# A change to a kernel

A Trainium2 kernel in Tile for eight cores. Each change is traced through the code before it is run; then its result is given, and at the end why.

## The inputs

From the reference program:

~~~python
D_MODEL = 1024
BATCH = 1
SEQ = 512
DEPTH = 1
CHUNK = 64
SSD_DIM = D_MODEL
SSD_HEAD_DIM = 64
SSD_HEADS = SSD_DIM // SSD_HEAD_DIM
SSD_NGROUPS = 2
SSD_STATE = 128
SSD_CONV = 4
POOL_DIM = D_MODEL
POOL_WINDOWS = (2, 4, 8, 16)
POOL_GROUPS = len(POOL_WINDOWS)
POOL_GROUP_DIM = POOL_DIM // POOL_GROUPS
MIX_DIM = SSD_DIM + POOL_DIM
CONV_DIM = SSD_DIM + 2 * SSD_NGROUPS * SSD_STATE
IN_DIM = SSD_DIM + CONV_DIM + SSD_HEADS + POOL_DIM
D_FF = 2816
NORM_EPS = 1e-6
kernel_name = "hybrid_ssd_pool_macaron_block"
_drawn_inputs = setup_float32
def setup_float32(seed: int = 0) -> dict:
    key = jax.random.key(0)
    ks = jax.random.split(key, 24)
    f32 = jnp.float32
    def nrm(k, shape, scale):
        return jax.random.normal(k, shape, f32) * scale
    def gain(k, shape):
        return 1.0 + 0.05 * jax.random.normal(k, shape, f32)
    L = DEPTH
    dt0 = jnp.exp(jax.random.uniform(ks[9], (L, SSD_HEADS), f32) * (math.log(0.1) - math.log(1e-3)) + math.log(1e-3))
    dt_bias = dt0 + jnp.log(-jnp.expm1(-dt0))
    return {
        "x": jax.random.normal(ks[0], (BATCH, SEQ, D_MODEL), f32),
        "ffn1_norm": gain(ks[1], (L, D_MODEL)),
        "ffn1_w_gate": nrm(ks[2], (L, D_MODEL, D_FF), D_MODEL ** -0.5),
        "ffn1_w_up": nrm(ks[3], (L, D_MODEL, D_FF), D_MODEL ** -0.5),
        "ffn1_w_down": nrm(ks[4], (L, D_FF, D_MODEL), D_FF ** -0.5),
        "mix_norm": gain(ks[5], (L, D_MODEL)),
        "w_in": nrm(ks[6], (L, D_MODEL, IN_DIM), D_MODEL ** -0.5),
        "conv_w": nrm(ks[7], (L, SSD_CONV, CONV_DIM), SSD_CONV ** -0.5),
        "conv_b": nrm(ks[8], (L, CONV_DIM), 0.02),
        "dt_bias": dt_bias,
        "a_log": jnp.log(jax.random.uniform(ks[10], (L, SSD_HEADS), f32, 1.0, 16.0)),
        "d_skip": gain(ks[11], (L, SSD_HEADS)),
        "ssd_norm": gain(ks[12], (L, SSD_DIM)),
        "pool_w": nrm(ks[13], (L, POOL_GROUPS, POOL_GROUP_DIM, POOL_GROUP_DIM), POOL_GROUP_DIM ** -0.5),
        "pool_scale": gain(ks[14], (L, POOL_DIM)),
        "w_out": nrm(ks[15], (L, MIX_DIM, D_MODEL), MIX_DIM ** -0.5),
        "ffn2_norm": gain(ks[16], (L, D_MODEL)),
        "ffn2_w_gate": nrm(ks[17], (L, D_MODEL, D_FF), D_MODEL ** -0.5),
        "ffn2_w_up": nrm(ks[18], (L, D_MODEL, D_FF), D_MODEL ** -0.5),
        "ffn2_w_down": nrm(ks[19], (L, D_FF, D_MODEL), D_FF ** -0.5),
        "final_norm": gain(ks[20], (D_MODEL,)),
    }
def setup_float32(seed=0):
    import zlib
    import numpy as np
    out = dict(_drawn_inputs(seed))
    spreads = {}
    factors = {'conv_b': 4.047, 'ffn2_norm': 3.817}
    for name, (base, spread) in spreads.items():
        noise = np.random.default_rng([zlib.crc32(name.encode()), seed]).standard_normal(out[name].shape)
        drawn = base * np.exp(spread * noise) if base else spread * noise
        out[name] = __import__('jax').numpy.asarray(drawn.astype(out[name].dtype))
    for name, factor in factors.items():
        out[name] = (out[name] * factor).astype(out[name].dtype)
    return out
def setup_inputs():
    return {k: jnp.asarray(v).astype(jnp.bfloat16) for k, v in setup_float32(0).items()}
~~~

## The kernel

This version passes the check below.

~~~python
import numpy as np
import ml_dtypes
import concourse.bass as bass
from concourse import mybir
AF = mybir.ActivationFunctionType
ALU = mybir.AluOpType
AX = mybir.AxisListType
BF = mybir.dt.bfloat16
F32 = mybir.dt.float32
GROUPS = [list(range(8))]
NH = 2
S = 512
D = 1024
TH = S // NH
T = TH // 8
Q = 128 // T
DW = D // Q
KQ = DW // 128
NT = TH // 128
NB = TH // 64
FF = 352
FT = [(0, 128), (128, 128), (256, 96)]
EPS = 1e-6
def input_shard_spec():
    ax = ("core_a", "core_b", "hbm")
    return {
        "ffn1_w_gate": (None, None, ax),
        "ffn1_w_up": (None, None, ax),
        "ffn1_w_down": (None, ax, None),
        "ffn2_w_gate": (None, None, ax),
        "ffn2_w_up": (None, None, ax),
        "ffn2_w_down": (None, ax, None),
        "dt_bias": (None, ax),
        "a_log": (None, ax),
        "d_skip": (None, ax),
    }
def _consts():
    p = np.arange(128)
    ident = (p[:, None] == p[None, :]).astype(np.float32)
    sel0 = 0.25 * ((p[:, None] % 16) == np.arange(16)[None, :])
    pair = (p[:, None] % T) == (p[None, :] % T)
    mask = np.where(p[None, :] >= p[:, None], 0.0, -1e30)
    tri = p[None, :] >= p[:, None]
    rest = np.concatenate([sel0, pair, mask, tri], axis=1)
    bands = np.zeros((4, 128, 272), np.float32)
    for g, w in enumerate((2, 4, 8, 16)):
        d = p[None, :] - p[:, None]
        inwin = (d >= 0) & (d < w)
        bands[g, :, 0:128] = inwin / np.minimum(p + 1, w)[None, :] - ident
        bands[g, :, 128:256] = inwin / w - ident
        tp = np.arange(16)
        dp = tp[None, :] + 128 - p[:, None]
        bands[g, :, 256:272] = (dp < w) / w
    b = ml_dtypes.bfloat16
    return ident.astype(b), rest.astype(b), bands.astype(b)
def kernel(tc, ins, outs):
    nc = tc.nc
    id_np, rest_np, bands_np = _consts()
    c_id = nc.inline_tensor(id_np, "c_id")
    c_rest = nc.inline_tensor(rest_np, "c_rest")
    c_bands = nc.inline_tensor(bands_np, "c_bands")
    out = outs[0]
    x = ins["x"][0]
    with (
        tc.sbuf_pool(name="w", bufs=1) as wp,
        tc.sbuf_pool(name="work", bufs=2) as kp,
        tc.psum_pool(name="mm", bufs=4) as pm,
        tc.psum_pool(name="sm", bufs=2) as psm,
        tc.psum_pool(name="pxp", bufs=1) as pxp,
        tc.psum_pool(name="pyp", bufs=1) as pyp_,
    ):
        def W(shape, dt, name, tag=None):
            return wp.tile(shape, dt, name=name, tag=tag or name)
        def K(shape, dt, tag, bufs=2):
            return kp.tile(shape, dt, name=tag, tag=tag, bufs=bufs)
        def PM():
            return pm.tile([128, 512], F32, name="mm", tag="mm")
        def PS():
            return psm.tile([128, 512], F32, name="sm", tag="sm")
        def PX():
            return pxp.tile([128, 512], F32, name="px", tag="px")
        DATA = mybir.DependencyInfo(mybir.DependencyClass.Sync, mybir.DependencyReason.DATA)
        pid = nc.sync.partition_id()
        grp = pid // 4
        pg = pid // 2
        dma = nc.sync.dma_start
        chain = []
        def cdma(depth=2, **kw):
            d = nc.sync.dma_start(**kw)
            if len(chain) >= depth:
                tc.add_manual_dep(d.ins, chain[-depth].name, DATA, reason="pace loads")
            chain.append(d.ins)
            return d
        def kview(ap):
            return ap.rearrange("(k p) c -> p k c", p=128)
        xt = [W([128, D], BF, f"xt{i}") for i in range(4)]
        wg1 = W([128, 8, FF], BF, "wg1")
        wu1 = W([128, 8, FF], BF, "wu1")
        wgv = kview(ins["ffn1_w_gate"][0])
        wuv = kview(ins["ffn1_w_up"][0])
        ident = W([128, 128], BF, "ident")
        prm0 = W([8, 128], BF, "prm0")
        prm = W([47, 128], BF, "prm")
        rest = W([128, 400], BF, "rest")
        nc.scalar.dma_start(out=ident[:], in_=c_id[:, :])
        nc.scalar.dma_start(out=prm0[:], in_=ins["ffn1_norm"][0].rearrange("(k p) -> k p", p=128))
        for i in range(2):
            dma(out=xt[i][:], in_=x[i * 128:(i + 1) * 128, :])
        for k in (0, 4):
            dma(out=wg1[:, k:k + 4], in_=wgv[:, k:k + 4])
        dma(out=wu1[:], in_=wuv[:])
        for i in range(2, 4):
            dma(out=xt[i][:], in_=x[i * 128:(i + 1) * 128, :])
        nc.scalar.dma_start(out=rest[:], in_=c_rest[:, :])
        wd1 = W([128, 3, D], BF, "wd1")
        dma(out=wd1[:, 0:2, :], in_=ins["ffn1_w_down"][0][0:256, :].rearrange("(j p) d -> p j d", p=128))
        dma(out=wd1[0:96, 2, :], in_=ins["ffn1_w_down"][0][256:352, :])
        for n, nm in enumerate(("mix_norm", "ffn2_norm", "ssd_norm", "pool_scale")):
            dma(out=prm[n * 8:(n + 1) * 8, :], in_=ins[nm][0].rearrange("(k p) -> k p", p=128))
        xres = [W([128, DW], BF, f"xres{h}") for h in range(NH)]
        for h in range(NH):
            for q in range(Q):
                dma(out=xres[h][q * T:(q + 1) * T, :],
                    in_=x[bass.ds(pid * T + h * TH, T), q * DW:(q + 1) * DW])
        wiv = kview(ins["w_in"][0])
        offs = {"B": 2048 + grp * 128, "C": 2304 + grp * 128, "x": 1024 + pid * 128,
                "z": pid * 128, "u": 2576 + pid * 128}
        win = {nm: W([128, 8, 130 if nm == "u" else 128], BF, f"win{nm}") for nm in offs}
        hv = W([128, 2, 2], BF, "hv")
        dsk = W([128, 1], BF, "dsk")
        for nm in ("u", "B", "C", "x", "z"):
            cdma(out=win[nm][:, :, 0:128], in_=wiv[:, :, bass.ds(offs[nm], 128)])
            if nm == "u":
                cdma(out=win["u"][:, :, 128:130], in_=wiv[:, :, bass.ds(2560 + pid * 2, 2)])
                for n, pn in enumerate(("dt_bias", "a_log")):
                    dma(out=hv[:, n, :], in_=ins[pn][0:1, :].to_broadcast([128, 2]))
                for hh in range(2):
                    dma(out=dsk[hh * 64:(hh + 1) * 64, :], in_=ins["d_skip"][0:1, hh:hh + 1].to_broadcast([64, 1]))
        coff = {"x": pid * 128, "B": 1024 + grp * 128, "C": 1280 + grp * 128}
        for n, nm in enumerate(("x", "B", "C")):
            dma(out=prm[32 + n * 4:36 + n * 4, :], in_=ins["conv_w"][0][:, bass.ds(coff[nm], 128)])
            dma(out=prm[44 + n:45 + n, :], in_=ins["conv_b"][0:1, bass.ds(coff[nm], 128)])
        band = W([128, 272], BF, "band")
        dma(out=band[:], in_=c_bands[bass.ds(pg, 1), :, :].rearrange("o p c -> p (o c)"))
        wpool = W([128, 8, 256], BF, "wpool")
        pwv = ins["pool_w"][0].rearrange("g (k p) d -> p (g k) d", p=128)
        for c in range(2):
            cdma(out=wpool[:, c * 4:(c + 1) * 4], in_=pwv[:, c * 4:(c + 1) * 4])
        wo = W([128, 16, D], BF, "wo")
        wov = kview(ins["w_out"][0])
        for c in (4, 5, 6, 7, 0, 1, 2, 3):
            cdma(out=wo[:, c * 2:(c + 1) * 2, :], in_=wov[:, c * 2:(c + 1) * 2, :])
        wg2 = W([128, 8, FF], BF, "wg2")
        wu2 = W([128, 8, FF], BF, "wu2")
        wgv2 = kview(ins["ffn2_w_gate"][0])
        wuv2 = kview(ins["ffn2_w_up"][0])
        for k in (0, 4):
            cdma(out=wg2[:, k:k + 4], in_=wgv2[:, k:k + 4])
            cdma(out=wu2[:, k:k + 4], in_=wuv2[:, k:k + 4])
        wd2 = W([128, 3, D], BF, "wd2")
        cdma(out=wd2[:, 0:2, :], in_=ins["ffn2_w_down"][0][0:256, :].rearrange("(j p) d -> p j d", p=128))
        cdma(out=wd2[0:96, 2, :], in_=ins["ffn2_w_down"][0][256:352, :])
        gf = W([128, DW], BF, "gf")
        for q in range(Q):
            cdma(out=gf[q * T:(q + 1) * T, :],
                 in_=ins["final_norm"][q * DW:(q + 1) * DW].unsqueeze(0).to_broadcast([T, DW]))
        ident32 = W([128, 128], BF, "ident32")
        nc.gpsimd.tensor_scalar(ident32[:], ident[:], 32.0, None, ALU.mult)
        identf = W([128, 128], F32, "identf")
        nc.gpsimd.tensor_copy(identf[:], ident[:])
        onesf = W([128, 128], F32, "onesf")
        nc.gpsimd.memset(onesf[:], 1.0)
        ones_bf = W([128, 128], BF, "ones_bf")
        nc.gpsimd.memset(ones_bf[:], 1.0)
        sel = W([128, NT, Q, 128], BF, "sel")
        nc.gpsimd.memset(sel[:], 0.0)
        pre = {}
        act = {}
        for nm in ("x", "B", "C"):
            pre[nm] = W([128, 3 + S], BF, f"pre{nm}")
            nc.gpsimd.memset(pre[nm][:, 0:3], 0.0)
            act[nm] = W([128, S], BF, f"act{nm}")
        for i in range(NT):
            for q in range(Q):
                nc.gpsimd.tensor_copy(sel[:, i, q, q * T + i * 16:q * T + i * 16 + 16], rest[:, 0:16])
        pair = W([128, 128], F32, "pair")
        nc.gpsimd.tensor_copy(pair[:], rest[:, 16:144])
        trif = W([128, 128], F32, "trif")
        nc.gpsimd.tensor_copy(trif[:], rest[:, 272:400])
        maskp = rest[:, 144:272]
        cv = W([128, 55], F32, "cv")
        def load_cols(src, n, c0):
            pt = PS()[:, 0:n]
            nc.tensor.matmul(pt, lhsT=src[:], rhs=ident[0:n, 0:n], start=True, stop=True)
            nc.vector.tensor_copy(cv[:, c0:c0 + n], pt)
        load_cols(prm0, 8, 0)
        g1, gm, g3, gs, gp = (cv[:, 8 * n:8 * n + 8] for n in range(5))
        cwc = lambda n, k: cv[:, 40 + n * 4 + k:41 + n * 4 + k]
        cbc = lambda n: cv[:, 52 + n:53 + n]
        I32 = mybir.dt.int32
        def rsqrt(src, shape, mul, add):
            v = nc.vector
            n = "_".join(map(str, shape[1:]))
            nx = K(shape, F32, f"rq_nx{n}")
            xx = K(shape, F32, f"rq_xx{n}")
            y = K(shape, F32, f"rq_y{n}")
            t = K(shape, F32, f"rq_t{n}")
            v.tensor_scalar(xx[:], src, mul, add, ALU.mult, ALU.add)
            v.tensor_scalar(t[:].bitcast(I32), xx[:].bitcast(I32), 1, None, ALU.logical_shift_right)
            v.tensor_scalar(nx[:], xx[:], -0.5, None, ALU.mult)
            v.tensor_scalar(y[:].bitcast(I32), t[:].bitcast(I32), -1, 0x5f3759df, ALU.mult, ALU.add)
            for _ in range(3):
                if shape[1:] == [1]:
                    v.scalar_tensor_tensor(t[:], y[:], nx[:], y[:], ALU.mult, ALU.mult)
                else:
                    v.tensor_tensor(t[:], y[:], y[:], ALU.mult)
                    v.tensor_tensor(t[:], t[:], nx[:], ALU.mult)
                v.scalar_tensor_tensor(y[:], t[:], 1.5, y[:], ALU.add, ALU.mult)
            return y
        xnT = [W([128, 8, TH], BF, f"xnT{h}") for h in range(NH)]
        def stage0(i):
            h, il = divmod(i, NT)
            junk = K([128, D], BF, "junk", 1)
            ss = K([128, 1], F32, "ss")
            nc.scalar.activation(junk[:], xt[i][:], AF.Square, accum_out=ss[:])
            r = rsqrt(ss[:], [128, 1], 1.0, D * EPS)
            dg = K([128, 128], BF, "dg")
            nc.vector.tensor_scalar(dg[:], ident32[:], r[:], None, ALU.mult)
            for hf in range(2):
                pt = PM().rearrange("p (k t) -> p k t", k=4)
                for k in range(4):
                    kt = hf * 4 + k
                    nc.tensor.matmul(pt[:, k, :], lhsT=xt[i][:, kt * 128:(kt + 1) * 128], rhs=dg[:],
                                     start=True, stop=True)
                nc.vector.tensor_tensor(
                    xnT[h][:, hf * 4:(hf + 1) * 4, il * 128:(il + 1) * 128], pt,
                    g1[:, hf * 4:(hf + 1) * 4].unsqueeze(2).to_broadcast([128, 4, 128]), ALU.mult)
        dest = {}
        for h in range(NH):
            for f in "ab":
                for i in range(NT):
                    dest[f"rb{f}{h}{i}"] = W([128, D], BF, f"rb{f}{h}{i}")
            for f in "mf":
                dest[f"ha{f}{h}"] = W([128, 8, 8 * T], BF, f"ha{f}{h}")
            dest[f"pr{h}"] = W([128, 8, T], BF, f"pr{h}")
            dest[f"yr{h}"] = W([128, 8, T], BF, f"yr{h}")
            dest[f"oa{h}"] = W([128, 8, DW], BF, f"oa{h}")
        turn = [0]
        def exchange(fn_kind, pairs, pat):
            sem = cc.sems[turn[0] % len(cc.sems)]
            turn[0] += 1
            inc = 0
            for dst, src in pairs:
                inc += cc.remote_dma_broadcast_einops(dst[:], src[:], remote_sem=sem, **{fn_kind: pat})
            cc.wait_inc(sem, inc, acquire=[dst[:] for dst, _ in pairs])
        def gate_up(rhs_of, wg, wu, korder=False):
            banks = []
            def mm(j, gu, k):
                f0, fs = FT[j]
                w = (wg, wu)[gu]
                nc.tensor.matmul(banks[j][0:fs, gu * TH:(gu + 1) * TH], lhsT=w[:, k, f0:f0 + fs], rhs=rhs_of(k),
                                 start=(k == 0), stop=(k == 7), skip_group_check=True)
            hid = []
            def evac(j):
                f0, fs = FT[j]
                pgt, put = banks[j][0:fs, 0:TH], banks[j][0:fs, TH:2 * TH]
                th = K([128, TH], BF, "th", 3)
                nc.scalar.activation(th[0:fs], pgt, AF.Tanh, scale=0.5)
                sg = K([128, TH], BF, "sg", 3)
                nc.vector.scalar_tensor_tensor(sg[0:fs], th[0:fs], 1.0, pgt, ALU.add, ALU.mult)
                hj = K([128, TH], BF, f"hid{j}")
                pm3 = lambda a: a.rearrange("f (s i a) -> f s i a", s=8, i=NT)
                nc.vector.tensor_tensor(hj[0:fs].rearrange("f (i s a) -> f s i a", s=8, i=NT),
                                        pm3(sg[0:fs]), pm3(put), ALU.mult)
                hid.append(hj)
            if korder:
                banks = [PM() for _ in range(3)]
                for gu in range(2):
                    for j in range(3):
                        for k in range(8):
                            mm(j, gu, k)
                        if gu:
                            evac(j)
            else:
                for j in range(3):
                    banks.append(PM())
                    for gu in range(2):
                        for k in range(8):
                            mm(j, gu, k)
                    evac(j)
            return hid
        def down(hid, wd, f, h):
            pairs = []
            for i in range(NT):
                pb = K([128, D], BF, "pb", 3)
                for n in range(2):
                    pd = PM()
                    for j, (f0, fs) in enumerate(FT):
                        nc.tensor.matmul(pd[:], lhsT=hid[j][0:fs, i * 128:(i + 1) * 128],
                                         rhs=wd[0:fs, j, n * 512:(n + 1) * 512], start=(j == 0), stop=(j == 2))
                    if n == 0:
                        nc.scalar.copy(pb[:, 0:512], pd[:])
                    else:
                        nc.vector.tensor_copy(pb[:, 512:1024], pd[:])
                pairs.append((dest[f"rb{f}{h}{i}"], pb))
            exchange("rearrange", pairs, "R (S a) f -> S (R a) f")
            return [d for d, _ in pairs]
        def reduce_x(rb, residuals):
            px = PX()[:, 0:DW]
            for n, rr in enumerate(residuals):
                nc.tensor.matmul(px, lhsT=ident[:], rhs=rr, start=(n == 0), stop=False, skip_group_check=True)
            for i in range(NT):
                for q in range(Q):
                    nc.tensor.matmul(px, lhsT=sel[:, i, q, :], rhs=rb[i][:, q * DW:(q + 1) * DW],
                                     start=False, stop=(i == NT - 1 and q == Q - 1), skip_group_check=True)
            return px
        def row_rstd(px):
            junk = K([128, DW], BF, "junk2", 1)
            ss = K([128, 1], F32, "ss2")
            nc.scalar.activation(junk[:], px, AF.Square, accum_out=ss[:])
            pt = PS()
            nc.tensor.matmul(pt[:, 0:1], lhsT=pair[:], rhs=ss[:], start=True, stop=True)
            return rsqrt(pt[:, 0:1], [128, 1], 1.0, D * EPS)
        def norm_gather(px, g, name):
            xb = W([128, DW], BF, f"xb{name}", f"xb{name[1]}")
            nc.vector.tensor_copy(xb[:], px)
            r = row_rstd(px)
            dg = K([128, 128], BF, "dg2")
            nc.vector.tensor_scalar(dg[:], ident32[:], r[:], None, ALU.mult)
            pt = PS()[:, 0:KQ * 128].rearrange("p (k q t) -> p k q t", k=KQ, q=Q)
            for k in range(KQ):
                nc.tensor.matmul(pt[:, k, :, :], lhsT=xb[:, k * 128:(k + 1) * 128], rhs=dg[:], start=True, stop=True)
            hs = K([128, 8 * T], BF, "hs")
            hsv = hs.rearrange("p (q k t) -> p k q t", q=Q, k=KQ)
            gv = g.rearrange("p (q k) -> p k q", q=Q)
            for k in range(KQ):
                nc.vector.tensor_tensor(hsv[:, k], pt[:, k], gv[:, k].unsqueeze(2).to_broadcast([128, Q, T]), ALU.mult)
            ha = dest[f"ha{name}"]
            exchange("repeat", [(ha, hs)], "R p f -> S p R f")
            lo = W([128, DW], BF, f"xlo{name}", f"xlo{name[1]}")
            nc.vector.tensor_tensor(lo[:], px, xb[:], ALU.subtract)
            return xb, lo, ha.rearrange("p r (k t) -> p r k t", k=8)
        Aneg = W([128, 2], F32, "Aneg")
        cdiag = W([128, 3, 4, 128], BF, "cdiag")
        cbh = W([128, 3], F32, "cbh")
        gsh = W([128, 8], F32, "gsh")
        dskf = W([128, 1], F32, "dskf")
        Ddiag = W([128, 128], BF, "Ddiag")
        def params():
            load_cols(prm, 47, 8)
            nc.scalar.activation(Aneg[:], hv[:, 1, :], AF.Exp)
            nc.vector.tensor_scalar(Aneg[:], Aneg[:], -1.0, None, ALU.mult)
            nc.vector.tensor_scalar(cbh[:], cv[:, 52:55], 0.5, None, ALU.mult)
            nc.vector.tensor_scalar(gsh[:], gs, 0.5, None, ALU.mult)
            nc.vector.tensor_copy(dskf[:], dsk[:])
            for n in range(3):
                for k in range(4):
                    nc.gpsimd.tensor_scalar(cdiag[:, n, k, :], ident[:], cwc(n, k), 0.5, ALU.mult, ALU.mult)
            nc.gpsimd.tensor_scalar(Ddiag[:], ident[:], dskf[:], None, ALU.mult)
        usb = [W([128, 128], BF, f"usb{i}") for i in range(4)]
        sz = [W([128, TH], BF, f"sz{h}") for h in range(NH)]
        dts = W([128, 4, 2], F32, "dts")
        dA = W([128, 4, 2], F32, "dA")
        ncs = W([128, 4, 2], F32, "ncs")
        Xd = W([128, 4, 128], BF, "Xd")
        def mixer_pool(h, ha):
            pu = PM()[:, 0:NT * 130].rearrange("p (i c) -> p i c", i=NT)
            rn = 128 // T
            for i in range(NT):
                for k in range(8):
                    for rr in range(rn):
                        nc.tensor.matmul(pu[rr * T:(rr + 1) * T, i, :], lhsT=ha[:, i * rn + rr, k, :],
                                         rhs=win["u"][:, k, :], start=(k == 0), stop=(k == 7), skip_group_check=True)
            g0 = h * NT
            v = K([128, NT, 2], F32, "v")
            nc.vector.tensor_tensor(v[:], pu[:, :, 128:130], hv[:, 0:1, :].to_broadcast([128, NT, 2]), ALU.add)
            nc.scalar.activation(dts[:, g0:g0 + NT, :], v[:], AF.Softplus)
            for i in range(NT):
                nc.vector.tensor_copy(usb[g0 + i][:], pu[:, i, 0:128])
            pp = PS()[:, 0:TH]
            for i in range(NT):
                gi = g0 + i
                bd = band[:, 0:128] if gi == 0 else band[:, 128:256]
                nc.tensor.matmul(pp[:, i * 128:(i + 1) * 128], lhsT=usb[gi][:], rhs=bd, start=True, stop=(gi == 0),
                                 skip_group_check=True)
                if gi > 0:
                    nc.tensor.matmul(pp[:, i * 128:i * 128 + 16], lhsT=usb[gi - 1][:], rhs=band[:, 256:272],
                                     start=False, stop=True, skip_group_check=True)
            po = K([128, 8, T], BF, "po")
            nc.vector.tensor_copy(po[:].rearrange("p r t -> p (r t)"), pp)
            pr = dest[f"pr{h}"]
            exchange("rearrange", [(pr, po)], "R p S f -> S p R f")
            nc.vector.tensor_tensor(dA[:, g0:g0 + NT, :], dts[:, g0:g0 + NT, :],
                                    Aneg[:].unsqueeze(1).to_broadcast([128, NT, 2]), ALU.mult)
            pc = PS()[:, 0:2 * NT].rearrange("p (i h) -> p i h", i=NT)
            for i in range(NT):
                for gj in range(g0 + i + 1):
                    nc.tensor.matmul(pc[:, i, :], lhsT=(trif if gj == g0 + i else onesf)[:], rhs=dA[:, gj, :],
                                     start=(gj == 0), stop=(gj == g0 + i), skip_group_check=True)
            csd = K([128, 2, NT, 128], F32, "csd", 1)
            csc = K([128, NT, 2], F32, "csc")
            nc.vector.tensor_copy(csc[:], pc)
            nc.vector.tensor_scalar(ncs[:, g0:g0 + NT, :], csc[:], -1.0, None, ALU.mult)
            nc.vector.tensor_tensor(csd[:], identf[:].unsqueeze(1).unsqueeze(1).to_broadcast([128, 2, NT, 128]),
                                    csc[:].rearrange("p i h -> p h i").unsqueeze(3).to_broadcast([128, 2, NT, 128]),
                                    ALU.mult)
            prow = PM().rearrange("p (h t) -> p h t", h=2)
            nc.tensor.matmul(prow, lhsT=onesf[:], rhs=csd[:].rearrange("p h i t -> p h (i t)"), start=True, stop=True)
            row = K([128, 2, TH], F32, "row")
            nc.scalar.copy(row[:], prow)
            cm = K([128, 2, NT, 128], F32, "cm")
            nc.vector.tensor_tensor(cm[:], row[:].rearrange("p h (i t) -> p h i t", i=NT),
                                    maskp.unsqueeze(1).unsqueeze(1).to_broadcast([128, 2, NT, 128]), ALU.add)
            return pr, row, cm
        def mixer_proj(h, ha):
            t0 = h * TH
            def proj(nm):
                p_ = PM()[:, 0:TH]
                pv = p_.rearrange("p (r t) -> p r t", r=8)
                for k in range(8):
                    nc.tensor.matmul(pv, lhsT=win[nm][:, k, :], rhs=ha[:, :, k, :], start=(k == 0), stop=(k == 7))
                return p_
            def conv(n, nm):
                pc = PM()[:, 0:TH]
                for k in range(4):
                    nc.tensor.matmul(pc, lhsT=cdiag[:, n, k, :], rhs=pre[nm][:, t0 + k:t0 + k + TH],
                                     start=(k == 0), stop=(k == 3))
                th = K([128, TH], BF, "thc", 3)
                nc.scalar.activation(th[:], pc, AF.Tanh, bias=cbh[:, n:n + 1])
                nc.vector.tensor_scalar(th[:], th[:], 1.0, None, ALU.add)
                nc.vector.scalar_tensor_tensor(act[nm][:, t0:t0 + TH], pc, cbh[:, n:n + 1], th[:], ALU.add, ALU.mult)
            order = ((1, "B"), (2, "C"), (0, "x"))
            for n, nm in order:
                p_ = proj(nm)
                nc.scalar.copy(pre[nm][:, 3 + t0:3 + t0 + TH], p_)
            pz = proj("z")
            tz = K([128, TH], BF, "tz")
            nc.scalar.activation(tz[:], pz, AF.Tanh, scale=0.5)
            nc.vector.scalar_tensor_tensor(sz[h][:], tz[:], 1.0, pz, ALU.add, ALU.mult)
            for n, nm in order:
                conv(n, nm)
        def mixer_attn(h, row, cm):
            t0 = h * TH
            g0 = h * NT
            ptx = PS()[:, 0:NT * 128].rearrange("p (i c) -> p i c", i=NT)
            for i in range(NT):
                nc.tensor.matmul(ptx[:, i, :], lhsT=act["x"][:, t0 + i * 128:t0 + (i + 1) * 128], rhs=ident[:],
                                 start=True, stop=True, skip_group_check=True)
            nc.vector.tensor_tensor(
                Xd[:, g0:g0 + NT, :].rearrange("p i (h c) -> p i h c", h=2),
                ptx.rearrange("p i (h c) -> p i h c", h=2),
                dts[:, g0:g0 + NT, :].unsqueeze(3).to_broadcast([128, NT, 2, 64]), ALU.mult)
            py = pyp_.tile([128, 512], F32, name="py", tag="py")[:, 0:TH]
            nc.tensor.matmul(py, lhsT=Ddiag[:], rhs=act["x"][:, t0:t0 + TH], start=True, stop=False,
                             skip_group_check=True)
            for j in range(g0 + NT):
                c0 = max(0, j - g0) * 128
                w = TH - c0
                pg_ = PM()[:, 0:w]
                nc.tensor.matmul(pg_, lhsT=act["B"][:, j * 128:(j + 1) * 128], rhs=act["C"][:, t0 + c0:t0 + TH],
                                 start=True, stop=True)
                E = K([128, 2, TH], BF, "E", 3)
                M = K([128, 2, TH], BF, "M", 3)
                for hh in range(2):
                    b_ = ncs[:, j, hh:hh + 1]
                    if j < g0:
                        nc.scalar.activation(E[:, hh, 0:w], row[:, hh, :], AF.Exp, bias=b_)
                    else:
                        jj = j - g0
                        nc.scalar.activation(E[:, hh, 0:128], cm[:, hh, jj, :], AF.Exp, bias=b_)
                        if w > 128:
                            nc.scalar.activation(E[:, hh, 128:w], row[:, hh, c0 + 128:TH], AF.Exp, bias=b_)
                nc.vector.tensor_tensor(M[:, :, 0:w], E[:, :, 0:w], pg_.unsqueeze(1).to_broadcast([128, 2, w]),
                                        ALU.mult)
                for hh in range(2):
                    nc.tensor.matmul(py[hh * 64:(hh + 1) * 64, c0:TH], lhsT=Xd[:, j, hh * 64:(hh + 1) * 64],
                                     rhs=M[:, hh, 0:w], start=False, stop=(j == g0 + NT - 1), skip_group_check=True)
            yg = K([128, 8, T], BF, "yg")
            nc.vector.tensor_tensor(yg[:].rearrange("p r t -> p (r t)"), py, sz[h][:], ALU.mult)
            yr = dest[f"yr{h}"]
            exchange("rearrange", [(yr, yg)], "R p S f -> S p R f")
            return yr
        def recv_pool(h, pr, xb, lo):
            pyp = PS()[:, 0:8 * T].rearrange("p (k t) -> p k t", k=8)
            for g in range(4):
                for dd in range(2):
                    for c in range(2):
                        nc.tensor.matmul(pyp[:, g * 2 + dd, :], lhsT=wpool[:, g * 2 + c, dd * 128:(dd + 1) * 128],
                                         rhs=pr[:, g * 2 + c, :], start=(c == 0), stop=(c == 1), skip_group_check=True)
            ypT = K([128, 8, T], BF, "ypT")
            nc.vector.tensor_tensor(ypT[:], pyp, gp.unsqueeze(2).to_broadcast([128, 8, T]), ALU.mult)
            px = PX()[:, 0:DW]
            nc.tensor.matmul(px, lhsT=ident[:], rhs=xb[:], start=True, stop=False, skip_group_check=True)
            nc.tensor.matmul(px, lhsT=ident[:], rhs=lo[:], start=False, stop=False, skip_group_check=True)
            for k in range(8):
                for q in range(Q):
                    nc.tensor.matmul(px[q * T:(q + 1) * T, :], lhsT=ypT[:, k, :],
                                     rhs=wo[:, 8 + k, q * DW:(q + 1) * DW], start=False, stop=False,
                                     skip_group_check=True)
            return px
        def recv_ssd(h, px, yr):
            sq = K([128, 8, T], BF, "sq")
            nc.scalar.activation(sq[:], yr[:], AF.Square)
            ps_ = PS()[:, 0:2 * T].rearrange("p (g t) -> p g t", g=2)
            for g in range(2):
                for r in range(4):
                    nc.tensor.matmul(ps_[:, g, :], lhsT=ones_bf[:], rhs=sq[:, g * 4 + r, :], start=(r == 0),
                                     stop=(r == 3), skip_group_check=True)
            ygg = K([128, 8, T], BF, "ygg")
            nc.vector.tensor_tensor(ygg[:], yr[:], gsh[:].unsqueeze(2).to_broadcast([128, 8, T]), ALU.mult)
            rr = rsqrt(ps_, [128, 2, T], 0.25 / 512, EPS)
            yn = K([128, 8, T], BF, "yn")
            for g in range(2):
                nc.vector.tensor_tensor(yn[:, g * 4:(g + 1) * 4, :], ygg[:, g * 4:(g + 1) * 4, :],
                                        rr[:, g, :].unsqueeze(1).to_broadcast([128, 4, T]), ALU.mult)
            for k in range(8):
                for q in range(Q):
                    nc.tensor.matmul(px[q * T:(q + 1) * T, :], lhsT=yn[:, k, :],
                                     rhs=wo[:, k, q * DW:(q + 1) * DW], start=False, stop=(k == 7),
                                     skip_group_check=True)
            return px
        def finish(h, s):
            px = reduce_x(s["rb"], [s["xb"][:], s["lo"][:]])
            r = row_rstd(px)
            ob = K([128, DW], BF, "ob")
            r32 = K([128, 1], F32, "r32")
            nc.vector.tensor_scalar(r32[:], r[:], 32.0, None, ALU.mult)
            nc.vector.scalar_tensor_tensor(ob[:], px, r32[:], gf[:], ALU.mult, ALU.mult)
            oa = dest[f"oa{h}"]
            exchange("repeat", [(oa, ob)], "R p f -> S p R f")
            ov = out[0].rearrange("(h r t) (q f) -> h q t r f", h=NH, r=8, q=Q)
            for q in range(Q):
                dma(out=ov[h, q], in_=oa[q * T:(q + 1) * T])
        A, B = dict(), dict()
        def ffn1_reduce(h, s):
            px = reduce_x(s["rb"], [xres[h][:]])
            s["xb"], s["lo"], s["ha"] = norm_gather(px, gm, f"m{h}")
        def ffn2_gather(h, s):
            px = recv_ssd(h, s["px"], s["yr"])
            s["xb"], s["lo"], s["ha"] = norm_gather(px, g3, f"f{h}")
        with tc.collective(replica_groups=GROUPS, shared_outs=[t[:] for t in dest.values()], sems=8) as cc:
            stage0(0)
            stage0(1)
            A["hid"] = gate_up(lambda k: xnT[0][:, k, :], wg1, wu1, korder=True)
            stage0(2)
            stage0(3)
            A["rb"] = down(A["hid"], wd1, "a", 0)
            B["hid"] = gate_up(lambda k: xnT[1][:, k, :], wg1, wu1)
            params()
            ffn1_reduce(0, A)
            B["rb"] = down(B["hid"], wd1, "a", 1)
            A["pr"], A["row"], A["cm"] = mixer_pool(0, A["ha"])
            mixer_proj(0, A["ha"])
            ffn1_reduce(1, B)
            A["yr"] = mixer_attn(0, A["row"], A["cm"])
            A["px"] = recv_pool(0, A["pr"], A["xb"], A["lo"])
            B["pr"], B["row"], B["cm"] = mixer_pool(1, B["ha"])
            ffn2_gather(0, A)
            mixer_proj(1, B["ha"])
            B["yr"] = mixer_attn(1, B["row"], B["cm"])
            B["px"] = recv_pool(1, B["pr"], B["xb"], B["lo"])
            A["hid"] = gate_up(lambda k: A["ha"][:, :, k, :], wg2, wu2)
            ffn2_gather(1, B)
            A["rb"] = down(A["hid"], wd2, "b", 0)
            B["hid"] = gate_up(lambda k: B["ha"][:, :, k, :], wg2, wu2)
            finish(0, A)
            B["rb"] = down(B["hid"], wd2, "b", 1)
            finish(1, B)
~~~

## The check

Each version is built for the chip and then run in the instruction-level simulator with its race detector on. The run must end, and the outputs must be finite and agree with the reference within bounds. A version can fail by a data race, a semaphore race, a deadlock, NaN or inf, wrong values, a read of memory that it has not written, or a refusal by the build. The simulator fills memory that was never written with NaN and refuses most reads of bytes that still belong to an earlier tile. Tile gives a tile its slot at its first write; tiles of one tag take their slots in the order in which the code first writes them, while other ready work may be reordered; a deadlock over slots is found when the kernel is built.

## Change 1, to the kernel above

~~~diff
--- before.py
+++ after.py
@@ -65,8 +65,8 @@
         tc.sbuf_pool(name="w", bufs=1) as wp,
         tc.sbuf_pool(name="work", bufs=2) as kp,
         tc.psum_pool(name="mm", bufs=4) as pm,
-        tc.psum_pool(name="sm", bufs=2) as psm,
-        tc.psum_pool(name="pxp", bufs=1) as pxp,
+        tc.psum_pool(name="sm", bufs=1) as psm,
+        tc.psum_pool(name="pxp", bufs=2) as pxp,
         tc.psum_pool(name="pyp", bufs=1) as pyp_,
     ):
         def W(shape, dt, name, tag=None):
@@ -539,6 +539,7 @@
             px = recv_ssd(h, s["px"], s["yr"])
             s["xb"], s["lo"], s["ha"] = norm_gather(px, g3, f"f{h}")
         with tc.collective(replica_groups=GROUPS, shared_outs=[t[:] for t in dest.values()], sems=8) as cc:
+            hi = tc.high_priority
             stage0(0)
             stage0(1)
             A["hid"] = gate_up(lambda k: xnT[0][:, k, :], wg1, wu1, korder=True)
@@ -546,23 +547,29 @@
             stage0(3)
             A["rb"] = down(A["hid"], wd1, "a", 0)
             B["hid"] = gate_up(lambda k: xnT[1][:, k, :], wg1, wu1)
+            with hi():
+                ffn1_reduce(0, A)
             params()
-            ffn1_reduce(0, A)
             B["rb"] = down(B["hid"], wd1, "a", 1)
             A["pr"], A["row"], A["cm"] = mixer_pool(0, A["ha"])
             mixer_proj(0, A["ha"])
-            ffn1_reduce(1, B)
+            with hi():
+                ffn1_reduce(1, B)
             A["yr"] = mixer_attn(0, A["row"], A["cm"])
             A["px"] = recv_pool(0, A["pr"], A["xb"], A["lo"])
             B["pr"], B["row"], B["cm"] = mixer_pool(1, B["ha"])
-            ffn2_gather(0, A)
+            with hi():
+                ffn2_gather(0, A)
             mixer_proj(1, B["ha"])
             B["yr"] = mixer_attn(1, B["row"], B["cm"])
             B["px"] = recv_pool(1, B["pr"], B["xb"], B["lo"])
             A["hid"] = gate_up(lambda k: A["ha"][:, :, k, :], wg2, wu2)
-            ffn2_gather(1, B)
+            with hi():
+                ffn2_gather(1, B)
             A["rb"] = down(A["hid"], wd2, "b", 0)
             B["hid"] = gate_up(lambda k: B["ha"][:, :, k, :], wg2, wu2)
-            finish(0, A)
+            with hi():
+                finish(0, A)
             B["rb"] = down(B["hid"], wd2, "b", 1)
-            finish(1, B)
+            with hi():
+                finish(1, B)
~~~

### Trace

1. The diff, in order.
 - Hunk 1: tag `sm` goes from 2 buffers to 1, and tag `px` goes from 1 to 2. Both are PSUM pools.
 - Hunk 2: `hi = tc.high_priority`, a new name used as `with hi():`.
 - Hunk 3a: `ffn1_reduce(0, A)` moves from after `params()` to before it, inside `hi()`. It touches `px`, two `sm` tiles, `cv`, `xb`, `lo`, `hs` and `dest["ham0"]`.
 - Hunk 3b: `ffn1_reduce(1, B)`, both `ffn2_gather` calls and both `finish` calls keep their places but go inside `hi()`.

2. PSUM space. Each tile is `[128, 512]` F32, which is 2048 bytes per partition, one bank. Before: 4 + 2 + 1 + 1 = 8 banks. After: 4 (`mm`) + 1 (`sm`) + 2 (`px`) + 1 (`py`) = 8. The Trainium skill's PSUM page gives 8 banks per partition, so the pools fit exactly.

3. Can one `sm` slot deadlock? The test is whether any `PS()` tile is still needed when the code next writes another one.
 - `load_cols`: one matmul, then `tensor_copy(cv[...], pt)`; finished.
 - `row_rstd`: a matmul into `pt[:, 0:1]`, then `rsqrt`, whose only read of `src` is its first line, `v.tensor_scalar(xx[:], src, ...)`. It is free before `norm_gather` writes its own `pt`.
 - `norm_gather`: KQ matmuls. T = 256/8 = 32, Q = 4, DW = 256, KQ = 2. Two `tensor_tensor` reads follow, and then it is free.
 - `mixer_pool`: `pp` is drained by `tensor_copy(po...)` before `pc` is written, and `pc` is drained by `tensor_copy(csc[:], pc)`.
 - `mixer_attn`: `ptx` is drained by the `Xd` multiply.
 - `recv_pool`: `pyp` is drained by the `ypT` multiply.
 - `recv_ssd`: `ps_` is read only by the first op of `rsqrt`.
 In every case the last reader precedes the next `PS()` write in code order and needs no later `sm` tile. The single slot serialises these tiles without a cycle.

4. Can two `px` slots break anything? The order of tiles is reduce 0, reduce 1, `recv_pool(0)` held into `ffn2_gather(0)`, `recv_pool(1)` held into `ffn2_gather(1)`, then finish 0 and finish 1. Each tile's last read (`lo` or `ob`) comes in the code before the next `PX()` first write, so even one slot sufficed. With two slots, neighbouring tiles sit in different banks, and a matmul with `start=True` clears only its own bank's bits. This place closes.

5. Does `hi()` alter the exchange semaphores? `sem = cc.sems[turn[0] % len(cc.sems)]` advances as the code is written. The order stays a0, m0, a1, pr0, m1, yr0, pr1, f0 and so on, because `params()` contains no `exchange`. The same index goes with the same transfer on every core. What `high_priority` does inside the scheduler is not printed; the dependency edges still come from the traced accesses.

6. The moved call: what does `ffn1_reduce(0, A)` read that `params()` used to prepare? Its first line is `px = reduce_x(s["rb"], [xres[h][:]])`.
 - `reduce_x` reads `ident`, `xres[0]`, `sel` and `rb`. `ident` and `xres` come from DMAs, `sel` from the memset and the copies out of `rest`, and `rb` from `down(..., "a", 0)`. All are written earlier in the code.
 - `row_rstd` reads `pair`, copied from `rest` earlier, and `ss2`, written just before by `accum_out`.
 - `norm_gather` reads `ident32`, which is ready, and the argument `g`, which here is `gm`.

7. Who writes `gm`? The line `g1, gm, g3, gs, gp = (cv[:, 8 * n:8 * n + 8] for n in range(5))` makes `g1` columns 0..7 and `gm` columns 8..15 of `cv`. The writers of `cv` are the two `load_cols` calls.
 - `load_cols(prm0, 8, 0)`, at setup: `cv[:, 0:8]`, columns 0..7.
 - `load_cols(prm, 47, 8)`, the first line of `params()`: `cv[:, 8:55]`, columns 8..54.
 There is no memset of `cv`, and no third call. Before the change, `params()` ran first in the code and filled columns 8..15. After it, the first trip of `ffn1_reduce` comes first.

8. Could the scheduler still place the `params()` copy ahead of the read? The read in `norm_gather` is `nc.vector.tensor_tensor(hsv[:, k], pt[:, k], gv[:, k].unsqueeze(2)..., ALU.mult)`, where `gv = g.rearrange("p (q k) -> p k q", q=Q)`. For k = 0 it takes `gm` columns 0, 2, 4, 6, which are `cv` columns 8, 10, 12, 14. For k = 1 it takes 9, 11, 13, 15. None is written by an instruction earlier in the trace. Dependencies follow trace order, so the later write of columns 8..54 becomes a write after this read and must wait for it. Raised priority only pulls the read earlier. The read therefore precedes the write on every schedule.

9. Does the tile hold memory already? `cv` received its slot at the `prm0` copy and has a tag of its own with one buffer, so columns 8..15 are allocated bytes that nothing has written. They are not another tile's live data that a release would order. The simulator's fill there is NaN.

10. Remaining moved reads. `ffn1_reduce(1, B)` comes after `params()`, so its `gm` is written. `g3` in both `ffn2_gather` calls, `gsh` in `recv_ssd` and `gp` in `recv_pool` all follow `params()`. `gf` in `finish` comes from a DMA. Only the half 0 reduce reads ahead of its writer.

11. Weighing. Banks, slots and exchange order close. The one fault is certain on every schedule: the half 0 mixer norm multiplies by `cv[:, 8:16]` before `load_cols(prm, 47, 8)` writes it. No build deadlock stands before it, since the slot orders have no cycle. The forecast is that the run stops on a read of memory never written. NaN further on would be the consequence of that read, so it ranks second.

Verdict before the run: it reads memory that it has not written, or goes out of bounds (chance of passing: 3 in 100).

### Result

The version read memory that it had not written, or went out of bounds.

~~~text
concourse.bass_interp.WorkerFailure: Worker process crashed during simulation: 1 (exit code 1), 2 (exit code 1), 3 (exit code 1), 4 (exit code 1), 5 (exit code 1), 6 (exit code 1), 7 (exit code 1), 8 (exit code 1)
Worker 1 raised RuntimeError: Attempt to read data for sbuf tensor cv_233 (id: 46) accessed memory that's uninitialized
(The other workers' errors are in this exception's `raised`, and on stderr.)
~~~

## Trying a fix

Steps 7 and 8 found this. The message's `cv_233` is the tile `cv`: `ffn1_reduce(0, A)` reads columns 8..15 before `load_cols(prm, 47, 8)` writes them. The repair issues that load first and leaves the rest of `params()` behind the reduce, as the change intended.

~~~diff
--- before.py
+++ after.py
@@ -348,5 +348,4 @@
         Ddiag = W([128, 128], BF, "Ddiag")
         def params():
-            load_cols(prm, 47, 8)
             nc.scalar.activation(Aneg[:], hv[:, 1, :], AF.Exp)
             nc.vector.tensor_scalar(Aneg[:], Aneg[:], -1.0, None, ALU.mult)
@@ -548,4 +547,5 @@
             A["rb"] = down(A["hid"], wd1, "a", 0)
             B["hid"] = gate_up(lambda k: xnT[1][:, k, :], wg1, wu1)
+            load_cols(prm, 47, 8)
             with hi():
                 ffn1_reduce(0, A)
~~~

All of `cv[:, 8:55]` is now written before `gm` is read, and `params()` still reads it later. `prm` is filled only by DMAs that wait on no compute. The load's `sm` tile is drained into `cv` before `row_rstd` writes the next, so one slot suffices; PSUM stays at 8 banks and the exchanges keep their order. The remaining risk is a race or wait that the raised priorities bring and the early stop hid. Chance of passing: 89 in 100.

The patched version passed the check.

The run confirms that loading `cv[:, 8:55]` ahead of the first reduce cures the fault; the patched version was not run on a chip. The rest of `params()` stays behind the reduce. The price is that this reduce again waits for all 47 rows of `prm`, though `gm` needs 8. The load could also stand directly after `load_cols(prm0, 8, 0)`.

## Why change 1 failed

The rule comes from the code's order and the message: a read depends only on writes traced before it, and a write traced later waits for the read instead of feeding it. Before the change, the call of `params()` in front of the first reduce protected `gm`. A chip would be harmed too (not run): the multiply would use whatever bytes SBUF held as the gain, and `exchange` would send the product to all cores.

The trace in hindsight. The forecast was right. Steps 7 and 8 decided it, and both hold: the two writers of `cv`, and a dependency that follows trace order. The recounts hold: 4 + 1 + 2 + 1 = 8 banks; T = 32, Q = 4, DW = 256, KQ = 2; columns 8, 10, 12, 14 for k = 0.

Step 5 left open what `high_priority` does inside the scheduler. The patched version keeps every `hi()` block, one `sm` buffer, two `px` buffers and the rest of `params()` behind the first reduce, so its pass bears out steps 3, 4 and 5 for the simulator.

To carry over. When a call is moved ahead of a setup function, follow each tile or slice that it reads, passed as an argument or not, to the line that writes those columns; another slice of that tile being written earlier does not cover them.
